# A change to a kernel

A Trainium2 kernel in Tile. Each change is traced through the code before it is run; then its result is given, and at the end why.

## The inputs

From the reference program:

~~~python
D_MODEL = 1024
BATCH = 1
SEQ = 256
DEPTH = 4
CTX_LEN = 256
GRID_W = 64
N_MIXERS = 3
MIXER_POOL = 0
MIXER_SSM = 1
MIXER_NAT = 2
N_POOL_LAYERS = (DEPTH + 2) // 3
N_SSM_LAYERS = (DEPTH + 1) // 3
N_NAT_LAYERS = DEPTH // 3
POOL_WINDOWS = (2, 4, 8, 16)
POOL_GROUP = D_MODEL // len(POOL_WINDOWS)
SSM_GROUP = 16
SSM_GROUPS = D_MODEL // SSM_GROUP
SSM_STATE = 64
SSM_DT_MIN = 1e-3
SSM_DT_MAX = 1e-1
SSM_MAX_REAL = -1e-4
NAT_HEADS = 16
NAT_HEAD_DIM = D_MODEL // NAT_HEADS
NAT_ROWS = 8
NAT_COLS = 16
D_FF = 2816
FFN_CONV = 3
RMS_EPS = 1e-6
NEG_INF = -1e30
kernel_name = "hybrid_pool_s5_natten_dit"
~~~

The reference program's inputs, by name, type and shape:

~~~text
x: float32 [1, 256, 1024]
c: float32 [1, 1024]
ctx: float32 [1, 256, 1024]
c_ctx: float32 [1024]
norm1_g: float32 [4, 1024]
norm2_g: float32 [4, 1024]
ada_w: float32 [4, 1024, 6144]
ada_b: float32 [4, 6144]
ffn_w_up: float32 [4, 1024, 5632]
ffn_conv_w: float32 [4, 3, 5632]
ffn_conv_b: float32 [4, 5632]
ffn_w_down: float32 [4, 2816, 1024]
pool_w: float32 [2, 4, 256, 256]
pool_b: float32 [2, 1024]
pool_scale: float32 [2, 1024]
s5_a_re: float32 [1, 2, 64, 64]
s5_a_im: float32 [1, 2, 64, 64]
s5_log_dt: float32 [1, 2, 64]
s5_b_re: float32 [1, 2, 64, 64, 16]
s5_b_im: float32 [1, 2, 64, 64, 16]
s5_c_re: float32 [1, 2, 64, 16, 64]
s5_c_im: float32 [1, 2, 64, 16, 64]
s5_d: float32 [1, 1024]
s5_w1: float32 [1, 1024, 1024]
s5_b1: float32 [1, 1024]
s5_w2: float32 [1, 1024, 1024]
s5_b2: float32 [1, 1024]
nat_w_qkv: float32 [1, 1024, 3072]
nat_w_o: float32 [1, 1024, 1024]
nat_rpb: float32 [1, 16, 15, 31]
final_g: float32 [1024]
~~~

## The kernel

This version passes the check below. Parts that the changes do not touch are left out, as marked.

~~~python
from contextlib import ExitStack
from functools import partial
import numpy as np
import concourse.bass as bass
import concourse.tile as tile
from concourse import mybir
F32 = mybir.dt.float32
F32R = mybir.dt.float32r
BF16 = mybir.dt.bfloat16
I32 = mybir.dt.int32
AF = mybir.ActivationFunctionType
ALU = mybir.AluOpType
P = 128
D = 1024
KD = D // P
T = 256
# ... lines 17 to 20 left out
WINS = (2, 4, 8, 16)
PW = P + max(WINS) // 2
# ... lines 23 to 34 left out
class Net:
# ... lines 36 to 43 left out
    def act(self, out, in_, func, **kw):
        return self.nc.scalar.activation(out, in_, func, **kw)
    def mm(self, out, lhsT, rhs, start, stop):
        return self.nc.tensor.matmul(out, lhsT, rhs, start=start, stop=stop)
# ... lines 48 to 51 left out
    def bank(self, name, shape=(P, 512), i=None):
        if i is None:
            i = self.n_bank = 1 - self.n_bank
        return self.psm.tile(list(shape), F32, tag=f"misc{i}", name=name)
    def add_bg(self, gen):
        self.bg.append(gen)
    def later(self, n, fn):
        self.due.append((self.now + n, fn))
# ... lines 60 to 65 left out
    def tick(self, us):
        self.slot()
        self.credit = min(self.credit, 4.0) + us
        for g in list(self.bg):
            while self.credit > 0:
                c = next(g, None)
                if c is None:
# ... lines 73 to 77 left out
    def finish(self, gen=None):
        for g in list(self.bg):
            if gen is None or g is gen:
                for _ in g:
                    self.slot()
                self.bg.remove(g)
        if gen is None:
# ... lines 85 to 89 left out
        self.raw, self.ready = {}, {}
        self.third = None, 0, 0
    def _dma(self):
# ... lines 93 to 97 left out
        t = self.wp.tile([P, 2048], F32, tag="raw", name=f"raw{j}", bufs=self.rb)
        self.nc.sync.dma_start(t[:, :n], ap)
        self.raw[j] = (t, n)
        self.n_dma += 1
        return True
    def w_tile(self, x, j):
# ... lines 104 to 106 left out
        return self.wp.tile([P, 2048], F32R, tag=f"w{x}", name=f"w{x}{j}", bufs=self.wb)
    def prep_hi(self):
# ... lines 109 to 113 left out
        steps = [slice(x, min(n, x + 1024)) for x in range(0, n, 1024)]
        self.half = t, hi, steps
        for s in steps:
            self.act(hi[:, s], t[:, s], AF.Copy)
    def prep_lo(self):
        j = self.n_prep
        t, hi, steps = self.half
        lo = self.w_tile("lo", j)
        for s in steps:
# ... lines 123 to 126 left out
    def prep_parts(self):
# ... lines 128 to 133 left out
        for s in halves:
            self.act(hi[:, s], t[:, s], AF.Copy)
# ... lines 136 to 160 left out
    def consts(self):
# ... lines 162 to 169 left out
        for d in range(KD):
            nc.sync.dma_start(self.h[d], a["hT"][d])
            if d == 1:
                self.eye = load("eye", [P, P])
                self.turn = load("turn", [P, 20])
# ... lines 175 to 196 left out
    def ada_load(self, l, b0, nb, i, tag="ada"):
        kk = 4 // nb
        pool, bufs = (self.up_, self.u_bufs) if tag == "u8" else (self.wp, {"ada": 2, "raw": self.rb}.get(tag, self.wb))
        w = pool.tile([P, kk, nb * 512], F32, tag=tag, name=f"ada{l}_{b0}_{i}", bufs=bufs)
# ... lines 201 to 210 left out
    def ada_turn(self, l, b0, nb, ps, bank=1):
        row = self.tp.tile([P, 512], F32, tag="sq", name=f"adr{l}_{b0}", bufs=2)
        self.act(row, ps, AF.Copy)
        yield
        pt = self.bank(f"adt{l}_{b0}", [P, 4, nb, 2], bank)
        sel = self.turn[:, 0:8] if nb == 4 else self.turn[:, 8:12]
# ... lines 217 to 226 left out
    def ada_init(self, chunks, slots, acc=None):
        self.ada_todo = [(*c[:3], i) for c in chunks for i in range(KD * c[2] // 4)]
        self.ada_ws = []
        if acc:
            self.ada_gen = self.ada_vec(chunks, *acc)
            steps = sum(len(c[3]) * KD * c[2] // 4 + acc[2] for c in chunks)
        else:
            self.ada_gen = self.ada()
            steps = sum(2 + KD * c[2] // 4 for c in chunks)
        self.ada_steps = [steps, slots, 0, 0]
    def ada_vec(self, chunks, pool, bufs, wait, lag):
        for l, b0, nb, engines in chunks:
            kk = 4 // nb
            n = 512 * nb
            sums = [pool.tile([P, 2048], F32, tag="u8" if pool is self.up_ else "ada_s", name=f"ads{l}_{b0}_{c}", bufs=bufs)
                    for c in range(len(engines))]
            for i in range(KD // kk):
                self.ada_ahead()
                w = self.ada_ws.pop(0)[1]
                for c, eng in enumerate(engines):
                    for k in range(kk):
                        x, y = self.cT[:, i * kk + k, c:c + 1], sums[c][:, n * k:n * k + n]
                        if i == 0:
                            self.act(y, w[:, k], AF.Copy, scale=x)
                        elif eng == "V" or eng == "M" and i < 2:
                            self.stt(y, w[:, k], x, y, ALU.mult, ALU.add)
                        else:
# ... lines 254 to 256 left out
                            self.act(t, w[:, k], AF.Copy, scale=x)
# ... lines 258 to 265 left out
    def ada_sum(self, l, b0, nb, sums, bank=1):
        ps = self.bank(f"adp{l}_{b0}", i=bank)
# ... lines 268 to 271 left out
        turn = self.ada_turn(l, b0, nb, ps, bank)
        next(turn)
        self.later(1, lambda: next(turn))
# ... lines 275 to 279 left out
    def ada_slot(self):
        st = self.ada_steps
        st[2] += 1
        while (st[3] + 1) * st[1] <= st[2] * st[0]:
            st[3] += 1
            if next(self.ada_gen, True):
                break
    def ada_ahead(self, n=2):
        while self.ada_todo and len(self.ada_ws) < n:
            c = self.ada_todo.pop(0)
            self.ada_ws.append((c, self.ada_load(*c)))
    def ada(self):
        while self.ada_ws or self.ada_todo:
            self.ada_ahead()
            l, b0, nb, _ = self.ada_ws[0][0]
            ps = self.bank(f"adp{l}_{b0}", i=1)
# ... lines 296 to 299 left out
            turn = self.ada_turn(l, b0, nb, ps)
            for hold in (True, False):
                next(turn)
                yield hold
    def start(self, tp, limit):
# ... lines 305 to 308 left out
        tiles, banks = {}, {}
# ... lines 310 to 312 left out
        def mm(b0, *js):
            for i in js:
                if i == 0:
                    banks[b0] = self.bank(f"adp0_{b0}", i=int(b0 == 4))
                self.ada_mm(banks[b0], nbs[b0], i, tiles.pop((b0, i)))
        def turn(b0):
            return self.ada_turn(0, b0, nbs[b0], banks[b0], int(b0 == 4))
        def steps(n):
            for _ in range(n):
                next(params)
        params = self.s5_params(tp)
        steps(1)
        es = ExitStack()
        pp = es.enter_context(self.tc.tile_pool(name="pool0", bufs=1))
        win = pp.tile([P, 4, 2 * PW], F32, tag="win", name="win")
        all1 = pp.tile([P, P], F32, tag="all1", name="all1")
        self.nc.gpsimd.memset(all1, 1.0)
        pm = es, pp, None, win
        self.pool_win(pm)
        load(0, 0, 1, 2, 3)
        self.consts2()
        load(0, 4, 5)
        ht = [self.wp.tile([P, 2, KD * P], F32, tag="wlo", name=f"ht{i}", bufs=self.wb) for i in range(2)]
        ht = [ht[t // 2][:, t % 2] for t in range(4)]
        hps = {}
        def flip(t, ds):
            for d in ds:
                if d % 4 == 0:
                    hps[t, d // 4] = ((self.psa, "acc") if d and t < 2 else (self.psu, "up"))[0].tile(
                        [P, 4, P], F32, tag="acc" if d and t < 2 else "up", name=f"hp{t}{d}")
                self.nc.tensor.transpose(hps[t, d // 4][:, d % 4], self.h[d][:, t * P:(t + 1) * P], self.eye)
        self.sq_pe_start(LC)
        for d in range(KD):
            self.sq_pe_sq(d, False)
# ... lines 347 to 354 stand in the diff
            for t in range(2, 4) if dh else ():
                flip(t, range(4, KD))
            for t in range(4):
                ps = hps.pop((t, dh)).rearrange("p d t -> p (d t)")
                o = ht[t][:, 512 * dh:512 * dh + 512]
                if t % 2:
# ... lines 361 to 366 stand in the diff
        self.pool_w(0, pm)
        mm(0, 1, 2)
        load(4, 0)
        ys = self.up_tiles("py", F32, 2 * T)
# ... lines 371 to 381 stand in the diff
                xs = slice(d * P, (d + 1) * P)
# ... lines 383 to 394 stand in the diff
                    u = us[d][:, c * T:(c + 1) * T]
                    self.act(u, ys[d][:, c * T:(c + 1) * T], AF.Copy, scale=self.gs[0][:, c, 0, d:d + 1])
                    self.stt(u, ew[:, d // 2], self.mod(0, 0, c, d), u, ALU.mult, ALU.add)
        pzs = {}
        def pool_z(*ds):
            for d in ds:
                g, i = divmod(d, 2)
                ps = pzs[d] = bank6(d, f"pz{d}")
                for k in range(2):
                    c0 = (2 * g + k) * T + i * P
                    self.mm(ps, pm[2][:, c0:c0 + P], us[2 * g + k], k == 0, k == 1)
        def pool_out(*ds):
            for d in ds:
                ps = pzs.pop(d)
                for c in LC:
                    cs = slice(c * T, (c + 1) * T)
                    self.act(ps[:, cs], ps[:, cs], AF.Identity, bias=self.pbs[:, 1, c, d:d + 1],
                             scale=self.pbs[:, 0, c, d:d + 1])
                self.nc.vector.tensor_add(self.h[d], self.h[d], ps)
                if d:
                    self.sq_pe_sq(d - 1, d % 2 == 0)
        pool_y(0)
        mm(0, 3)
        pool_y(1)
        mm(0, 4)
        load(4, 1)
        load(4, 2)
        pool_y(2)
        mm(0, 5)
        load(4, 3)
        pool_y(3)
        mm(0, 6)
        mm(0, 7)
# ... lines 428 to 434 stand in the diff
        pool_y(4)
# ... lines 436 to 442 stand in the diff
        mm(4, 2)
        load(6, 1)
        load(6, 2)
        pool_y(7)
        steps(1)
        pool_u(4, 5)
        pool_z(0)
        mm(4, 3)
        load(6, 3)
        t = turn(4)
        next(t)
        pool_u(6, 7)
        load(6, 4, 5, 6)
        pool_z(1)
        next(t)
        self.pool_bias(0, 0, LC, pm)
        self.sq_pe_start(LC, 1)
        pool_z(2)
        pool_out(0)
        mm(6, 0)
        load(6, 7)
        pool_z(3)
        pool_out(1)
        steps(1)
        mm(6, 1)
        self.limit = limit
        self._fill_dma()
        self.consts3()
        pool_z(4)
        pool_out(2)
        steps(1)
        pool_z(5)
        pool_out(3)
        steps(1)
        self.sq_pe_add(0)
        pool_z(6)
        pool_out(4)
        steps(1)
        self.sq_pe_add(1)
        pool_z(7)
        pool_out(5)
        steps(1)
        mm(6, 2)
        self.sq_pe_add(2)
        mm(6, 3)
        self.sq_pe_add(3)
        pool_out(6)
        steps(1)
        mm(6, 4)
        self.sq_pe_add(4)
        pool_out(7)
        self.sq_pe_sq(KD - 1, True)
        es.close()
        mm(6, 5)
        self.sq_pe_add(5)
        mm(6, 6)
# ... lines 499 to 527 stand in the diff
        self.sq_acc, self.sq_conds, self.sq_last = None, conds, None
    def tok(self, conds=None):
        conds = self.sq_conds if conds is None else conds
        return slice(min(conds) * T, (max(conds) + 1) * T)
    def sq(self, d):
        s = self.tok()
        n = s.stop - s.start
        q = self.tp.tile([P, 2 * T], F32, tag="sq", name="sq", bufs=2)
        for x in range(0, n, n if d < KD - 1 else T):
            y = min(n, x + T) if d == KD - 1 else n
            self.act(q[:, x:y], self.h[d][:, s.start + x:s.start + y], AF.Square)
        if d == 0:
            self.sq_acc = q
        elif d < KD - 1:
            if d == 1:
                self.sq_sum = self.tp.tile([P, 2 * T], F32, tag="sqa", name="sqa", bufs=1)
            self.nc.gpsimd.tensor_add(self.sq_sum[:, :n], self.sq_acc[:, :n], q[:, :n])
            self.sq_acc = self.sq_sum
        else:
            self.sq_last = q
    def warm(self, func):
        self.act(self.tp.tile([P, 1], F32, tag="warm", name="warm", bufs=1), self.eps, func)
    def sq_pe_start(self, conds, bank=0):
        self.sq_conds = conds
        self.ssq = self.bank("ssq", i=bank)
        self.sqs = {}
    def sq_eps(self, ps):
        for j in range((self.tok().stop - self.tok().start) // P):
            self.mm(ps[32 * j:32 * j + 32, :P], self.ones, self.eps_d.to_broadcast([P, P]), True, False)
    def sq_pe_sq(self, d, vector):
        s = self.tok()
        n = s.stop - s.start
        tag, bufs = ("sqa", 1) if d % 3 == 2 else ("sq", 2)
        q = self.sqs[d] = self.tp.tile([P, 2 * T], F32, tag=tag, name="sq", bufs=bufs)[:, :n]
# ... lines 562 to 583 left out
    def rstd_col(self):
        ps, self.ssq = self.ssq, None
        x = self.rsqrt(ps, P)
        pc = self.bank("rsc", [P, 4], 1)
        self.mm(pc, x, self.turn[:, 0:8:2], True, True)
# ... lines 589 to 591 left out
    def rstd(self, bank=0, also=lambda: None, apart=False):
        n = self.tok().stop - self.tok().start
        ng = n // P
        ps, self.ssq = self.ssq, None
        if ps is None:
            ps = self.bank("ssq", i=0)
# ... lines 598 to 605 left out
        if apart:
            rs = [self.psa.tile([P, T], F32, tag="acc", name="rstd"), self.bank("rstd", [P, T], bank)]
# ... lines 608 to 610 left out
        rb = self.rb_all = self.bank("rstd", i=bank)
# ... lines 612 to 637 left out
    def ffn(self, l, conds, after, adas=()):
# ... lines 639 to 644 left out
        if adas is not None:
# ... lines 646 to 648 left out
        if l:
# ... lines 650 to 654 left out
            next(parts, None)
            uh, ul = self.new_u(n)
            self.split_mod(l, 1, conds, r, uh, ul, range(2))
            next(parts, None)
# ... lines 659 to 662 left out
        def conv():
            while pend:
# ... lines 665 to 680 left out
                taps.append((f, *ts))
        def gate():
            while taps:
# ... lines 684 to 686 left out
                gated.append((f, tv))
        def halve():
            while gated:
# ... lines 690 to 692 left out
                self.act(hi[:, :n], tv, AF.Copy)
# ... lines 694 to 706 left out
        def pair(f):
            self.ada_ahead()
            if f == 0:
                lag = (4, 8, 3, 3)[l]
                ws = [self.take()]
                for k in range(KD + lag):
                    if k < KD:
                        up(0, ws[0], k)
                    if k >= lag:
                        up(1, ws[1], k - lag)
                    if k == 0:
                        for ds in {0: ((2, 4), (4, 6), (6, KD)), 1: ((2, KD),)}.get(l, ((2, 3), (3, 6), (6, KD))):
                            self.split_mod(l, 1, conds, r, uh, ul, range(*ds))
                            next(parts, None)
                        next(parts, None)
                        ws.append(self.take())
                        if not full:
                            self._prep()
            elif f > 1:
                ws = self.take()
                for k in range(KD):
                    up(f, ws, k)
            if full:
                self.ahead()
                conv()
            else:
                flow()
                if f == 0:
                    pend.append((f, *first.pop(f)))
                    conv()
                self.ahead()
            if f in first:
                pend.append((f, *first.pop(f)))
            self.ada_slot()
            self.tick(3.8 if full else 0.6)
            if full:
                if f == NF - 1:
                    conv()
                    self._prep()
                gate()
                halve()
        def down(part, last):
# ... lines 749 to 775 left out
            for d in range(KD):
# ... lines 777 to 790 left out
                if last and d == KD - 2 and l != 2 and self.n_use == self.n_prep < self.limit:
                    parts = self.prep_parts()
                    for _ in range(3):
                        next(parts, None)
# ... lines 795 to 798 left out
                if last:
# ... lines 800 to 802 left out
                    if d == KD - 1:
                        for _ in parts:
# ... lines 805 to 812 left out
        for part, (f0, f1) in enumerate(PARTS):
            last = part == len(PARTS) - 1
            for f in range(*ups(l, part)):
                pair(f)
            if last:
                for _ in self.ada_gen:
# ... lines 819 to 823 left out
    def pool_load(self, l):
        es = ExitStack()
        pp = es.enter_context(self.tc.tile_pool(name=f"pool{l}", bufs=1))
        w = (pp.tile([P, 2048], F32, tag="pw", name="pw") if l else
             self.wp.tile([P, 2048], F32, tag="raw", name="pw", bufs=self.rb))
        return es, pp, w, pp.tile([P, 4, 2 * PW], F32, tag="win", name="win")
    def pool_w(self, l, pm):
        self.nc.sync.dma_start(pm[2], self.a["poolw"][l // 3])
    def pool_win(self, pm):
        self.nc.sync.dma_start(pm[3], self.a["win"])
# ... lines 834 to 843 left out
    def pool_z(self, conds, pm, us, gp):
        for t in range(self.tok(conds).start // P, self.tok(conds).stop // P):
# ... lines 846 to 853 left out
            self.act(z, ps, AF.Copy)
# ... lines 855 to 859 left out
    def pool_y(self, conds, pm, ds, also=lambda: None):
        for d in ds:
# ... lines 862 to 865 left out
            for c in conds:
                o = ps[:, c * T:(c + 1) * T]
                za, zb = self.pz[2 * c, gp][:, xs], self.pz[2 * c + 1, gp][:, xs]
                w = pm[3][:, d // 2]
                self.mm(o[:, :PW], za, w[:, :PW], True, False)
                self.mm(o[:, T - PW:PW], zb, w[:, PW:3 * PW - T], False, True)
                self.mm(o[:, PW:], zb, w[:, 3 * PW - T:], True, True)
# ... lines 873 to 878 left out
            self.nc.vector.tensor_add(hc, hc, q[:, self.tok(conds)])
            if d > 0:
                self.sq_pe_sq(d - 1, d % 4)
            if d > 2:
                self.sq_pe_add(d - 3)
        if ds[-1] == KD - 1:
            self.sq_pe_sq(KD - 1, True)
            also()
            for d in range(KD - 3, KD):
                self.sq_pe_add(d)
            pm[0].close()
    def s5_params(self, tp):
        nc, a, sp = self.nc, self.a, self.sp
        G, V = nc.gpsimd, nc.vector
        n = 64
        dt_ = lambda nm, sh: self.tc.dram_tile(sh, F32, name=nm)
        self.dB = dt_("s5dB", [KD, P, 2, 4, 2, 2, 64])
        self.dC = dt_("s5dC", [KD, P, 2, 2, 512])
        self.dK = dt_("s5dK", [KD, P, 8, 128])
        self.dR = dt_("s5dR", [KD, P, 2, 2, 4, 64])
        self.dA = dt_("s5dA", [8, 2, 32, 2, 2, 64])
        raw = tp.tile([P, 3, n], F32, tag="s5raw", name="s5raw")
        G.dma_start(raw, a["s5a"])
        self.s5pw = pw = sp.tile([P, 2, 8, n], F32, tag="s5pw", name="s5pw")
        self.s5lo = lo = sp.tile([P, 2, 8, n], F32, tag="s5lo", name="s5lo")
        self.s5hi = hi = sp.tile([P, 2, 4, n], F32, tag="s5hi", name="s5hi")
        self.s5ap = ap = tp.tile([P, 2, 8, n], F32, tag="s5ap", name="s5ap")
        self.s5r8 = self.cp.tile([P, n], F32, tag="s5r8", name="s5r8")
        self.s5dm = sp.tile([P, 16], F32, tag="s5dm", name="s5dm")
        self.s5d = sp.tile([P, KD], F32, tag="s5d", name="s5d")
        G.dma_start(self.s5dm, a["dmask"])
        G.dma_start(self.s5d, a["s5d"])
        G.memset(hi[:, 0, 0], 1.0)
# ... lines 912 to 917 stand in the diff
        def ts(in_, s1, op0, s2=None, op1=None, out=None):
            out = new() if out is None else out
            if op1 is None:
                V.tensor_scalar(out, in_, s1, None, op0=op0)
            else:
                V.tensor_scalar(out, in_, s1, s2, op0=op0, op1=op1)
            return out
        def tt(x, y, op, out=None):
            out = new() if out is None else out
            V.tensor_tensor(out, x, y, op=op)
            return out
        def fused(x, s1, y, op0, op1):
            out = new()
            self.stt(out, x, s1, y, op0, op1)
            return out
        def rnd(x, scale):
            y = ts(x, scale, ALU.mult)
            ts(y, 12582912.0, ALU.add, out=y)
            return ts(y, 12582912.0, ALU.subtract, out=y)
        def reduce(x, kk, parts):
            r = x
            for c in parts:
                r = fused(kk, -c, r, ALU.mult, ALU.add)
            return r
        def poly(r, cs):
            p = ts(r, cs[0], ALU.mult)
            for c in cs[1:-1]:
                self.stt(p, p, c, r, ALU.add, ALU.mult)
            return ts(p, cs[-1], ALU.add, out=p)
        def exp(x):
            kk = rnd(x, 1.4426950408889634)
            r = reduce(x, kk, (0.693359375, -2.12194440e-4))
            p = poly(r, [1.0 / 5040, 1.0 / 720, 1.0 / 120, 1.0 / 24, 1.0 / 6, 0.5, 1.0, 1.0])
            ts(kk, -126.0, ALU.max, 127.0, ALU.min, out=kk)
# ... lines 952 to 963 stand in the diff
            ore, oim = o if isinstance(o, tuple) else (o[:, 0], o[:, 1])
            V.tensor_sub(ore, t[:, 0], u[:, 0])
            V.tensor_add(oim, t[:, 1], u[:, 1])
        def csq(o, x):
            t = pair()
            V.tensor_mul(t, x, x)
            V.tensor_sub(o[:, 0], t[:, 0], t[:, 1])
            self.stt(o[:, 1], x[:, 0], 2.0, x[:, 1], ALU.mult, ALU.mult)
        lim = raw[:, 1]
        dt = tp.tile([P, n], F32, tag="s5dt", name="s5dt")
        V.tensor_copy(dt, exp(raw[:, 2]))
        th = tt(lim, dt, ALU.mult)
        kq = rnd(th, 0.6366197723675814)
        r = reduce(th, kq, (1.5703125, 4.837512969970703e-4, 7.54978995489188e-8))
        z = tt(r, r, ALU.mult)
        sn = poly(z, [2.7557319e-6, -1.98412698e-4, 8.33333333e-3, -1.66666667e-1, 1.0])
        tt(sn, r, ALU.mult, out=sn)
        yield
        cs = poly(z, [-2.7557319e-7, 2.48015873e-5, -1.38888889e-3, 4.16666667e-2, -0.5, 1.0])
        q4 = rnd(kq, 0.25)
        k2 = fused(q4, -4.0, kq, ALU.mult, ALU.add)
        ksq = tt(k2, k2, ALU.mult)
        sw = ts(ksq, 1.0, ALU.is_equal)
        ev = ts(sw, -1.0, ALU.mult, 1.0, ALU.add)
        sg = ts(ksq, -0.5, ALU.mult, 1.0, ALU.add)
        tt(ev, sg, ALU.mult, out=ev)
        od = tt(sw, k2, ALU.mult)
        w1 = tp.tile([P, 2, 1, n], F32, tag="s5w1", name="s5w1")
        tt(tt(ev, cs, ALU.mult), tt(od, sn, ALU.mult), ALU.subtract, out=w1[:, 0, 0])
        tt(tt(ev, sn, ALU.mult), tt(od, cs, ALU.mult), ALU.add, out=w1[:, 1, 0])
        wp = tp.tile([P, 2, 1, n], F32, tag="s5wp", name="s5wp")
        for c in range(2):
            V.tensor_copy(wp[:, c, 0].rearrange("p (m d j) -> p m d j", d=2, j=4),
# ... lines 997 to 999 left out
        ts(raw[:, 0], -1e-4, ALU.min, out=lre[:, 0, 0])
        ts(lim, -1.0, ALU.mult, out=lre[:, 1, 0])
        er = tp.tile([P, n], F32, tag="s5er", name="s5er")
        xr = tt(lre[:, 0, 0], dt, ALU.mult)
        V.tensor_copy(er, exp(xr))
        A = lambda i, j=None: ap[:, :, i - 1:(j or i + 1) - 1]
        V.tensor_mul(ap[:, :, 0], w1[:, :, 0], er[:, None].to_broadcast([P, 2, n]))
        csq(A(2), A(1))
        cmul(A(3, 5), A(1, 3), A(2))
        cmul(A(5, 9), A(1, 5), A(4))
        yield
        r2 = tt(er, er, ALU.mult)
        r4 = tt(r2, r2, ALU.mult)
        tt(r4, r4, ALU.mult, out=self.s5r8)
        den = tp.tile([P, n], F32, tag="s5den", name="s5den")
        tt(tt(lre[:, 0, 0], lre[:, 0, 0], ALU.mult), tt(lim, lim, ALU.mult), ALU.add, out=den)
        V.reciprocal(den, den)
        f0 = tp.tile([P, 2, 1, n], F32, tag="s5f", name="s5f0", bufs=2)
        f1 = tp.tile([P, 2, 1, n], F32, tag="s5f", name="s5f1", bufs=2)
        V.tensor_copy(f1[:, 1, 0], ap[:, 1, 0])
        ts(ap[:, 0, 0], -1.0, ALU.add, out=f1[:, 0, 0])
        cmul(f0, f1, lre)
        V.tensor_mul(f0[:, :, 0], f0[:, :, 0], den[:, None].to_broadcast([P, 2, n]))
        yield
        V.tensor_copy(pw[:, 0, 0], f0[:, 0, 0])
        ts(f0[:, 1, 0], -1.0, ALU.mult, out=pw[:, 1, 0])
        for i, j in ((1, 5), (5, 8)):
            m = j - i
            t, u = pair(m), pair(m)
            re, im = (f0[:, c:c + 1].to_broadcast([P, 2, m, n]) for c in range(2))
            V.tensor_mul(t, A(i, j), re)
            V.tensor_mul(u, A(i, j)[:, ::-1], im)
            V.tensor_sub(pw[:, 0, i:j], t[:, 0], u[:, 0])
# ... lines 1033 to 1047 stand in the diff
        for k in range(4):
            self.mm(ps[:64, k], self.s5ap[:, c, 4 * kh + k], self.eye, True, True)
        yield
        t = self.tp.tile([P, 4, 2, 64], F32, tag="t", name="s5ft", bufs=3)
        for dr in range(2):
            x = slice(32 * dr, 32 * dr + 32)
            n0 = 4 * (kh if dr else 1 - kh)
            self.act(t[x].rearrange("q n g p -> q n (g p)"), ps[x] if dr else ps[x][:, ::-1], AF.Copy)
            self.nc.sync.dma_start(self.dA[n0:n0 + 4, dr, :, c].rearrange("n q g p -> q n (g p)"),
                                   t[x].rearrange("q n g p -> q n (g p)"))
        yield
    def s5_phases(self, m):
        G = self.nc.gpsimd
        rt = self.sp.tile([P, 2, 8, 64], F32, tag="s5ct", name="s5rt", bufs=2)
        tmp = self.sp.tile([P, 8, 4, 16], F32, tag="s5gt", name="s5rv", bufs=1)[:, :, :, :8]
        shape = [P, 8, 4, 8]
        cols = slice(8 * m, 8 * m + 8)
        lo, hi = self.s5lo, self.s5hi
        lv = [lo[:, i, :, cols].rearrange("p k c -> p c k")[:, :, None].to_broadcast(shape) for i in range(2)]
        hv = [hi[:, i, :, cols].rearrange("p k c -> p c k")[:, :, :, None].to_broadcast(shape) for i in range(2)]
        for o, (i, j), op in ((0, (0, 1), ALU.subtract), (1, (1, 0), ALU.add)):
            half = rt[:, o, :, 32:]
            out = half.rearrange("p c (a b) -> p c a b", b=8)
            G.tensor_tensor(out, hv[0], lv[i], op=ALU.mult)
            G.tensor_tensor(tmp, hv[1], lv[j], op=ALU.mult)
            G.tensor_tensor(out, out, tmp, op=op)
            G.tensor_scalar(rt[:, o, :, 0:32][:, :, ::-1], half, 1.0 - 2.0 * o, None, op0=ALU.mult)
        G.memset(rt[:, :, :, 63:64], 0.0)
        G.dma_start(self.dR[m].rearrange("p c d j n -> p (c d j n)"), rt.rearrange("p c d n -> p (c d n)"))
    def s5_tables(self):
        nc, a, sp = self.nc, self.a, self.sp
        todo = [(m, dr, hf) for m in range(KD) for dr in range(2) for hf in range(2)]
        self.s5in, self.s5bc, self.s5kb = [], [], {}
        def load(i):
            if i < len(todo):
                m, dr, hf = todo[i]
                p0 = 4 * m + 2 * hf
                if hf == 0:
                    ct = sp.tile([P, 2, 4, 16], F32, tag="s5bc", name="s5bc", bufs=2)
                    nc.sync.dma_start(ct, a["s5c"][:, :, dr, p0:p0 + 4])
                    bd = sp.tile([P, 2, 4, 2, 16], F32, tag="s5bd", name="s5bd", bufs=2)
                    nc.sync.dma_start(bd, a["s5bd"][:, :, dr, p0:p0 + 4])
                    self.s5bc.append((ct, bd))
                bt = sp.tile([P, 2, 2, 128], F32, tag="s5bt", name="s5bt", bufs=3)
                src = a["s5bT"][:, dr, p0:p0 + 2]
                nc.sync.dma_start(bt, bass.AP(tensor=src.tensor, offset=src.offset,
                                              ap=[[src.ap[0][0], 16], [0, 8], [1, 512]]))
                fa = sp.tile([P, 2, 2, 128], F32, tag="s5fl", name="s5fl", bufs=2)
                src = self.dA[:, dr, p0:p0 + 2]
                nc.sync.dma_start(fa, bass.AP(tensor=src.tensor, offset=src.offset,
                                              ap=[[0, 16], [src.ap[0][0], 8], [1, 512]]))
                self.s5in.append((bt, fa))
# ... lines 1100 to 1105 stand in the diff
            self.s5_piece(m, dr, hf)
            if i % 4 == 2:
                self.s5_phases(i // 4)
            if i == 28:
                self.s5_loads(("b0", "c0"))
            yield -2.0
        for _ in range(4):
            yield -0.1
        self.sp = None
        self.s5room.close()
        self.s5pre = self.s5room.enter_context(self.tc.tile_pool(name="s5pre", bufs=1, side="right"))
        self.s5_loads(("r2", "b3", "k2"))
    def s5_states(self, m, dr):
        nc, sp = self.nc, self.sp
        G = nc.gpsimd
        c0 = 32 * dr + 4 * m
        bc, bd = self.s5bc.pop(0)
        tg = sp.tile([P, 4, 8, 16], F32, tag="s5gt", name="s5gt", bufs=1)
        ct = sp.tile([P, 2, 4, 8, 16], F32, tag="s5ct", name="s5ct", bufs=2)
        idx = slice(None) if dr == 0 else slice(None, None, -1)
        shape = [P, 4, 8, 16]
        cre, cim = (bc[:, i][:, :, None].to_broadcast(shape) for i in range(2))
        pr, pi = (self.s5pw[:, i, :, c0:c0 + 4][:, idx].rearrange("p n j -> p j n")[:, :, :, None].to_broadcast(shape)
                  for i in range(2))
        for o, x, y, op in ((0, (cre, pr), (cim, pi), ALU.add), (1, (cre, pi), (cim, pr), ALU.subtract)):
            G.tensor_tensor(ct[:, o], *x, op=ALU.mult)
            G.tensor_tensor(tg, *y, op=ALU.mult)
            G.tensor_tensor(ct[:, o], ct[:, o], tg, op=op)
        self.s5now = bd, ct
    def s5_piece(self, m, dr, hf):
        nc, sp, V = self.nc, self.sp, self.nc.vector
        bT, fa = self.s5in.pop(0)
        ba = bT
        tv = sp.tile([P, 2, 2, 128], F32, tag="s5vt", name="s5vt", bufs=1)
# ... lines 1140 to 1144 left out
        def products():
# ... lines 1146 to 1150 left out
            if dr == 0:
                self.s5kb[m] = self.bank(f"s5kb{m}", [P, 2, 8, 16], 0)
# ... lines 1153 to 1160 left out
        def fold():
            kb = self.s5kb.pop(m)
            kk = sp.tile([P, 15, 16], F32, tag="s5kk", name=f"s5kk{m}", bufs=1)
            self.act(kk[:, 8:15], kb[:, 0, 1:8], AF.Copy)
            self.act(kk[:, 0:8], kb[:, 1], AF.Copy)
# ... lines 1166 to 1174 left out
    def s5_load(self, what, m):
# ... lines 1176 to 1179 left out
        if what != "U":
            tag = S5HOME[f"{what}{m}"]
            pool, bufs = (self.s5pre, 1) if tag[0] == "x" else (self.wp, self.wb)
# ... lines 1183 to 1202 left out
    def s5_ahead(self, d):
# ... lines 1204 to 1214 left out
        slot = lambda nm: self.up_.tile([P, 4 * 2 * T], F32, tag="u8", name=nm, bufs=self.u_bufs)
# ... lines 1216 to 1219 left out
        for c in range(2):
            self.act(us[:, :, d % 2, 32 * (1 - c):32 * (1 - c) + 32],
                     self.h[d][:, c * T:(c + 1) * T].rearrange("p (c s) -> p s c", s=8), AF.Copy,
# ... lines 1223 to 1234 left out
    def s5_mixer(self, l):
# ... lines 1236 to 1240 left out
        pp = self.s5pool = scans.enter_context(self.tc.tile_pool(name="s5m", bufs=1))
        dG = [self.tc.dram_tile([P, 8, 128], F32, name=f"s5dG{i}") for i in range(4)]
        rts, ys = [], []
        for i in range(2):
            ys.append([pp.tile([P, n], F32, tag=f"y{n}{i}", name=f"y{n}{i}", bufs=1) for n in (1028, 1024)])
# ... lines 1246 to 1248 left out
        rs = pp.tile([P, 2, 32], F32, tag="rs", name="rs")
        v = self.tp.tile([P, 2, 32, 8], F32, tag="t", name="rsm", bufs=3)
        V.tensor_mul(v, self.rb_all.rearrange("p (c t s) -> p c t s", c=2, s=8)[:, ::-1],
                     self.turn[:, 12:20][:, None, None, :].to_broadcast([P, 2, 32, 8]))
        V.tensor_reduce(rs, v, axis=mybir.AxisListType.X, op=ALU.add)
        rs = rs.rearrange("p c t -> p (c t)")
        for i in range(2):
            rts.append([])
            for d in range(2):
# ... lines 1258 to 1260 left out
                rts[i].append(t)
# ... lines 1262 to 1270 left out
        def v_mm(m):
# ... lines 1272 to 1275 left out
            vps[m] = [self.psu.tile([P, 2, 4, 64], F32, tag="up", name=f"v{m}_{dr}") for dr in range(2)]
# ... lines 1277 to 1283 left out
        def decay(m):
            if m >= KD:
                return
            for d in range(2):
                cols = self.s5r8[:, 32 * d + 4 * m:32 * d + 4 * m + 4]
                self.act(rts[m % 2][d][:, :, :, 1:], cols[:, None, :, None].to_broadcast([P, 2, 4, 63]), AF.Copy)
        def turned(m):
            if m < KD:
                sn = self.s5tab["r", m][:, 1]
                self.act(signs[m % 2][:, :, 0], sn, AF.Copy)
                self.act(signs[m % 2][:, :, 1], sn, AF.Copy, scale=-1.0)
        def scan(m):
            cs = self.s5tab.pop(("r", m))[:, 0][:, :, None].to_broadcast([P, 2, 2, 256])
            sn = signs[m % 2]
            g = pp.tile([P, 2, 2, 256], F32, tag="g", name="g", bufs=2)
            vs = [v.rearrange("p c j n -> p c (j n)") for v in vps.pop(m)]
            xs = []
            for v, d in zip(vs, range(2)):
                x = self.tp.tile([P, 2, 256], F32, tag="sq", name="x2", bufs=2)
                V.tensor_mul(x, v[:, ::-1], sn[:, d])
                xs.append(x)
# ... lines 1305 to 1318 left out
        def z_mm(m):
# ... lines 1320 to 1324 left out
            pss = [self.psa.tile([P, 4, 64], F32, tag="acc", name=f"z{m}_{g2}") for g2 in range(2)]
# ... lines 1326 to 1348 left out
        sp = {}
        def split_hi(mp):
            if mp % 2 == 0:
                for x in "hl":
                    sp[x] = self.up_.tile([P, 4, 8, 64], F32R, tag="u8", name=f"g{x}{mp}", bufs=self.u_bufs)
            for i in range(2):
                hi, lo = (sp[x][:, 2 * (mp % 2) + i] for x in "hl")
                self.act(hi, gt[mp // 2][:, :, mp % 2, i], AF.Copy)
                gh.append(hi.rearrange("p t c -> p (t c)"))
                gl.append(lo.rearrange("p t c -> p (t c)"))
# ... lines 1359 to 1372 left out
        def glu_mm(dp, kh, ws, ds=(0, 1)):
            wh, wl = ws
            for i in ds:
                for k in range(4):
                    for w in range(2):
                        c0 = ((i * 4 + k) * 2 + w) * P
                        if kh == 0 and k == 0:
                            nm = f"glu{dp}{i}{w}"
                            pss[2 * dp + i, w] = (self.psu.tile([P, 512], F32, tag="up", name=nm) if dp % 2 == 0 or dp == 3 and i else
                                                  self.psa.tile([P, 512], F32, tag="acc", name=nm) if i == 0 else
                                                  self.bank(nm))
# ... lines 1384 to 1403 left out
        def step(x, m, fn):
            fn(m)
# ... lines 1406 to 1482 left out
    def nat_mixer(self, l):
# ... lines 1484 to 1486 left out
        pp = es.enter_context(self.tc.tile_pool(name="nat", bufs=1))
# ... lines 1488 to 1490 left out
        for ds in ((0, 3), (3, 5), (5, 7), (7, 8)):
            self.split_mod(l, 0, LC, r, uh, ul, range(*ds))
            next(parts, None)
        for _ in parts:
            pass
        v = pp.tile([P, 4, D], F32, tag="v", name="v")
        BIAS = 6
        biases = [pp.tile([P, 2 * T], F32, tag=f"bias{i}", name=f"bias{i}") for i in range(BIAS)]
# ... lines 1499 to 1503 left out
        qh, ql, kk = ([pp.tile([P, 2, n], F32R, tag=f"{x}{i}", name=f"{x}{i}") for i in range(3)]
# ... lines 1505 to 1511 left out
        for vh in range(2):
            pss = [self.psu.tile([P, 512], F32, tag="up", name=f"v{vh}{t}") if vh == 0 else
                   self.psa.tile([P, 512], F32, tag="acc", name=f"v{vh}{t}") if t < 2 else self.bank(f"v{vh}{t}")
# ... lines 1515 to 1526 left out
            for t in range(4):
                self.act(v[:, t, 512 * vh:512 * vh + 512], pss[t], AF.Copy)
        self.warm(AF.Exp)
        oh, ol = [], []
        for x, o in (("h", oh), ("l", ol)):
            t = self.wp.tile([P, KD, T], F32R, tag="ada", name=f"o{x}", bufs=2)
            o.extend(t[:, j] for j in range(KD))
        def keys(b):
            def key_parts(i):
                t = kk[(2 * b + i) % 3]
                for x, xs in enumerate(half):
                    self.act(t[xs, x], ks[i][xs], AF.Copy)
                for x, xs in enumerate(half):
                    V.tensor_sub(t[half[1 - x], x], ks[i][xs], t[xs, x].bitcast(F32))
            def query_parts():
                for i in range(2):
                    m = (2 * b + i) % 3
                    for x, xs in enumerate(half):
                        for ys in half:
                            self.act(qh[m][ys, x], qs[i][xs], AF.Copy, scale=HD ** -0.5)
# ... lines 1547 to 1556 left out
            for i in range(2):
                ks.append(self.bank(f"k{b}{i}"))
# ... lines 1559 to 1567 left out
            ps = self.bank(f"q{b}", [P, 2, T])
# ... lines 1569 to 1580 left out
        def score(n, i):
            g, qt = divmod(i, 2)
            ps = self.psu.tile([P, 512], F32, tag="up", name=f"s{n}_{i}")
# ... lines 1584 to 1589 left out
            st = pp.tile([P, 4], F32, tag="st", name="st", bufs=6)
# ... lines 1591 to 1594 left out
            exps.append((p, st, nc.gpsimd if j % 2 and n < N - 1 else V))
# ... lines 1596 to 1601 left out
        def turn(n, i):
            g, qt = divmod(i, 2)
            if qt == 0:
                pts[n, g] = pp.tile([P, 4, T], F32, tag="pt", name="pt", bufs=4)
            p = probs.pop((n, i))
            ps = (self.psu.tile([P, 4, P], F32, tag="up", name=f"pt{n}_{i}") if n < N - 3 else
                  self.bank(f"pt{n}_{i}", [P, 4, P]))
            for kt in range(4):
                nc.tensor.transpose(ps[:, kt], p[:, kt * P:(kt + 1) * P], self.eye)
            self.act(pts[n, g][:, :, qt * P:(qt + 1) * P], ps, AF.Copy)
        def value(n, kt):
# ... lines 1613 to 1618 left out
            if kt == 3:
                o = ots.pop(n)
                self.act(oh[n], o[:, :T], AF.Copy)
                V.tensor_sub(ol[n], o[:, :T], oh[n].bitcast(F32))
        N = HEADS // 2
        def attend(n):
            for i in range(4):
                if n == N:
                    norm()
                if 0 < n <= N:
                    turn(n - 1, i)
# ... lines 1630 to 1636 left out
        for b in range(N // 2):
            units = [u for n in (2 * b - 2, 2 * b - 1) if b for u in (attend(n),)]
            done, total = 0, TOT[b]
            for j, _ in enumerate(keys(b)):
                if b == N // 2 - 1 and j > 7:
                    parts = parts if j > 8 else self.prep_parts()
                    next(parts, None)
                while units and (done + 1) * 12 <= (j + (b > 1)) * total:
                    if next(units[0], 0) == 0:
# ... lines 1646 to 1648 left out
            for u in units:
                for _ in u:
                    pass
        for _ in parts:
# ... lines 1653 to 1656 left out
        for n in (N - 2, N - 1):
            for _ in attend(n):
# ... lines 1659 to 1661 left out
        steps = iter([(k, i) for k in range(KD - 2) for i in range(2)])
        parts = self.prep_parts()
        for n in (N, N + 1):
            for j, _ in enumerate(attend(n)):
                if n == N + 1 or j > 5:
                    next(parts, None)
                for k, i in steps:
# ... lines 1669 to 1672 left out
        for b in range(4):
# ... lines 1674 to 1676 left out
            if b == 3:
                parts = self.prep_parts()
                for _ in range(3):
                    next(parts, None)
            steps = [(k, i) for k in range(0 if b else KD - 2, KD) for i in range(2)]
            for k, i in steps if b < 3 else sorted(steps, key=lambda x: x[1]):
# ... lines 1683 to 1689 left out
        for _ in parts:
# ... lines 1691 to 1707 left out
    def run(self):
        tc, nc, a = self.tc, self.nc, self.a
        with ExitStack() as es:
            pool = lambda n, **k: es.enter_context(tc.tile_pool(name=n, **k))
            self.cp = pool("cp", bufs=1)
            self.wp = pool("wp", bufs=1)
# ... lines 1714 to 1733 left out
            self.sp = self.s5room.enter_context(tc.tile_pool(name="s5t", bufs=1, side="right"))
            with tc.tile_pool(name="s5p", bufs=1) as tp:
# ... lines 1736 to 1770 left out
            for gp in range(2):
                self.pool_z(LO, pm, us, gp)
                next(self.ada_gen)
# ... lines 1774 to 1781 left out
    def ffn_blocks(self, l):
        up, dn, res = self.a["wup"], self.a["wdn"], []
        for part, (f0, f1) in enumerate(PARTS):
            res += [up[l, f] for f in range(*ups(l, part))]
            for d in range(0, KD, 2):
                res.append(dn[l, d // 2, :, 2 * f0 * P:2 * f1 * P])
# ... lines 1788 to 1801 left out
def _layouts(i):
# ... lines 1803 to 1823 left out
    turn = np.zeros((P, 20), f)
    turn[np.arange(P), 12 + np.arange(P) % 8] = 1
    for j in range(4):
        for c in range(2):
            turn[32 * j + c, 2 * j + c] = 1
            turn[32 * j + c, 8 + 2 * (j % 2) + c] = 1
    o["turn"] = turn
    t = np.arange(T)
    win = np.zeros((4, T, T), f)
    for gi, w in enumerate(WINS):
        lo, hi = np.clip(t - w // 2, 0, T - 1), np.clip(t + w - 1 - w // 2, 0, T - 1)
        win[gi] = ((t[:, None] >= lo) & (t[:, None] <= hi)) / (hi - lo + 1) - np.eye(T)
    o["win"] = con(np.transpose(np.concatenate([win[:, :P, :PW], win[:, P:, T - PW:]], 2), (1, 0, 2)))
# ... lines 1837 to 1886 left out
~~~

## The check

Each version is built for the chip and then run in the instruction-level simulator with its race detector on. The run must end, and the outputs must be finite and agree with the reference within bounds. A version can fail by a data race, a semaphore race, a deadlock, NaN or inf, wrong values, a read of memory that it has not written, or a refusal by the build. The simulator fills memory that was never written with NaN and refuses most reads of bytes that still belong to an earlier tile. Tile gives a tile its slot at its first write; tiles of one tag take their slots in the order in which the code first writes them, while other ready work may be reordered; a deadlock over slots is found when the kernel is built. The race detector takes semaphore waits and drains, with what follows from them, as order. Queue order serves between TensorE's matmuls and transposes, except in the row-tile case below; on another engine it does not order a compute instruction's write after an earlier compute instruction's read, whatever the distance. It also counts as data races, when nothing orders them, two engines on one PSUM bank and 32-partition quadrant, reads included; two matmuls from different row tiles of one tiling mode into one bank and quadrant; and two Pool instructions in which different Q7 cores both read or both write the same 16 partitions, the cores being counted from each operand's start partition. A wait on an engine's compute instruction covers its earlier compute instructions. Most reads of SBUF or PSUM bytes last written under another tensor's name are refused, padding included.

## Change 1, to the kernel above

~~~diff
--- before.py
+++ after.py
@@ -347,8 +347,20 @@
             self.sq_pe_add(d)
             for t in range(4 if d < 4 else 2):
                 flip(t, (d,))
+        def windows(o, za, zb, g):
+            w = win[:, g]
+            self.mm(o[:, :PW], za, w[:, :PW], True, False)
+            self.mm(o[:, T - PW:PW], zb, w[:, PW:3 * PW - T], False, True)
+            self.mm(o[:, PW:], zb, w[:, 3 * PW - T:], True, True)
+        ew = pp.tile([P, 4, T], F32, tag="ew", name="ew")
+        def pool_e(i):
+            ps = self.bank(f"ew{i}", i=1)
+            for g in range(2):
+                windows(ps[:, g * T:(g + 1) * T], all1, all1, 2 * i + g)
+            self.act(ew[:, 2 * i:2 * i + 2].rearrange("p g t -> p (g t)"), ps, AF.Copy)
         load(0, 6)
         steps(1)
+        pool_e(0)
         mm(0, 0)
         rc = self.rstd_col()
         for dh in range(2):
@@ -361,6 +373,7 @@
                     self.nc.vector.tensor_scalar(o, ps, rc[:, t:t + 1], None, op0=ALU.mult)
                 else:
                     self.act(o, ps, AF.Copy, scale=rc[:, t:t + 1])
+        pool_e(1)
         steps(3)
         load(0, 7)
         pm = es, pp, pp.tile([P, 2048], F32, tag="pw", name="pw"), win
@@ -371,11 +384,6 @@
         def bank6(i, nm):
             return (self.psa.tile([P, 512], F32, tag="acc", name=nm) if i % 3 == 2 else
                     self.psu.tile([P, 512], F32, tag="up", name=nm))
-        def windows(o, za, zb, g):
-            w = win[:, g]
-            self.mm(o[:, :PW], za, w[:, :PW], True, False)
-            self.mm(o[:, T - PW:PW], zb, w[:, PW:3 * PW - T], False, True)
-            self.mm(o[:, PW:], zb, w[:, 3 * PW - T:], True, True)
         def pool_y(*ds):
             for d in ds:
                 ps = bank6(d, f"py{d}")
@@ -383,12 +391,6 @@
                 for c in LC:
                     windows(ps[:, c * T:(c + 1) * T], ht[2 * c][:, xs], ht[2 * c + 1][:, xs], d // 2)
                 self.act(ys[d], ps, AF.Copy)
-        ew = pp.tile([P, 4, T], F32, tag="ew", name="ew")
-        def pool_e(i):
-            ps = bank6(i, f"ew{i}")
-            for g in range(2):
-                windows(ps[:, g * T:(g + 1) * T], all1, all1, 2 * i + g)
-            self.act(ew[:, 2 * i:2 * i + 2].rearrange("p g t -> p (g t)"), ps, AF.Copy)
         def pool_u(*ds):
             for d in ds:
                 for c in LC:
@@ -428,7 +430,6 @@
         load(6, 0)
         t = turn(0)
         next(t)
-        pool_e(0)
         next(t)
         us = self.up_tiles("pu", F32, 2 * T)
         pool_u(0, 1)
@@ -436,7 +437,6 @@
         mm(4, 0)
         pool_u(2)
         pool_y(5)
-        pool_e(1)
         mm(4, 1)
         pool_u(3)
         pool_y(6)
@@ -499,29 +499,26 @@
         for d in range(6, KD):
             self.sq_pe_add(d)
         fat = [self.s5_fat(j) for j in range(4)]
+        t = turn(6)
         def also():
-            for g in fat[:2]:
-                next(g)
+            mm(6, 7)
+            next(t)
+            next(fat[0])
         r = self.rstd(1, also=also, apart=True)
-        for g in fat[:2]:
-            next(g)
-        mm(6, 7)
-        steps(5)
         parts = self.prep_parts()
         next(parts)
-        t = turn(6)
         next(t)
-        next(fat[2])
+        for g in fat[1:]:
+            next(g)
         next(parts)
-        next(t)
-        next(fat[3])
         uh, ul = self.new_u()
         self.split_mod(0, 1, LC, r, uh, ul, range(2))
-        for g in fat[2:]:
+        for g in fat:
             next(g)
         next(parts)
         next(parts)
         self.pre = r, uh, ul, parts
+        self.s5rest = params
     def mod(self, l, ch, c, d):
         return self.mods[l][:, c, 8 * ch + d:8 * ch + d + 1]
     def sq_start(self, conds):
@@ -912,6 +909,7 @@
         G.memset(hi[:, 1, 0], 0.0)
         yield
         k = [0]
+        late = []
         def new(dt=F32):
             k[0] += 1
             return tp.tile([P, n], dt, tag="s5x", name=f"s5x{k[0]}", bufs=14)
@@ -952,12 +950,14 @@
             e = new(I32)
             V.tensor_scalar(e, kk, 127.0, 8388608.0, op0=ALU.add, op1=ALU.mult)
             return tt(p, e.bitcast(F32), ALU.mult)
-        def pair(m=1):
+        def pair(m=1, i=0):
             k[0] += 1
+            if late:
+                return sp.tile([P, 2, 4, n], F32, tag=("s5vt", "s5gt")[i], name=f"s5y{k[0]}", bufs=1)[:, :, :m]
             return self.tp.tile([P, 2, 4, n], F32, tag="t", name=f"s5y{k[0]}", bufs=3)[:, :, :m]
         def cmul(o, x, y):
             m = x.shape[2]
-            t, u = pair(m), pair(m)
+            t, u = pair(m), pair(m, 1)
             re, im = (y[:, i:i + 1].to_broadcast([P, 2, m, n]) for i in range(2))
             V.tensor_mul(t, x, re)
             V.tensor_mul(u, x[:, ::-1], im)
@@ -1033,15 +1033,19 @@
             self.stt(pw[:, 1, i:j], t[:, 1], -1.0, u[:, 1], ALU.mult, ALU.subtract)
         yield
         new_w = lambda i: tp.tile([P, 2, 1, n], F32, tag="s5w", name=f"s5w{i}", bufs=4)
-        w2, w8, w16, w32 = (new_w(i) for i in (2, 8, 16, 32))
+        w2, w8 = (new_w(i) for i in (2, 8))
         L = lambda i, j=None: lo[:, :, i:(j or i + 1)]
         H = lambda i: hi[:, :, i:i + 1]
-        for fn in (lambda: csq(w2, wp), lambda: csq(L(0), w2), lambda: csq(w8, L(0)), lambda: cmul(L(1), L(0), w8),
+        w16, w32 = H(2), H(3)
+        fns = (lambda: csq(w2, wp), lambda: csq(L(0), w2), lambda: csq(w8, L(0)), lambda: cmul(L(1), L(0), w8),
                    lambda: csq(w16, w8), lambda: cmul(L(2, 4), L(0, 2), w16), lambda: csq(w32, w16),
                    lambda: cmul(L(4, 8), L(0, 4), w32), lambda: csq(H(1), w32), lambda: csq(H(2), H(1)),
-                   lambda: cmul(H(3), H(2), H(1))):
+                   lambda: cmul(H(3), H(2), H(1)))
+        for fn in fns:
             fn()
             yield
+            if not late and fn is fns[5]:
+                late.append(1)
     def s5_fat(self, j):
         c, kh = divmod(j, 2)
         ps = self.psu.tile([P, 4, P], F32, tag="up", name="s5fat")
@@ -1100,6 +1104,8 @@
         load(0)
         yield -0.5
         for i, (m, dr, hf) in enumerate(todo):
+            for _ in range(3 if i < 2 else 0):
+                next(self.s5rest, None)
             load(i + 1)
             if hf == 0:
                 self.s5_states(m, dr)
~~~

### Trace

1. The diff, hunk by hunk.
- Hunk 1: `windows`, the `ew` tile and `pool_e` are defined earlier. `pool_e` now uses `self.bank(..., i=1)`, tag misc1, and `pool_e(0)` is issued before `mm(0, 0)`.
- Hunk 2: `pool_e(1)` comes after the `ht` loop.
- Hunks 3 to 6: the old definitions and both old calls go, with their tags "up".
- Hunk 7: `mm(6, 7)` and the first `next(t)` of `turn(6)` move into `also()`, where the first step of `fat[0]` stays. `steps(5)` goes, fats 1 to 3 start together, and `self.s5rest = params` is set.
- Hunks 8 and 9: `late`, and `pair(m, i)` choosing `s5vt` or `s5gt` in `sp`.
- Hunk 10: w16 and w32 become `H(2)` and `H(3)` of `s5hi`, and `late` is set after fns[5].
- Hunk 11: `s5_tables` advances `s5rest` three times at i = 0 and at i = 1.

2. Names and inputs of the early `pool_e`. It reads `win` and `all1`. `self.pool_win(pm)` issues the DMA into `pm[3]`, which is `win`, and `gpsimd.memset(all1, 1.0)` stands before that; both precede hunk 1 in the code. `windows` uses the closure name `win`, already bound. `ew` is still a tile of `pp`, and `es.close()` comes after the last `pool_u`. Every name is bound before use.

3. What is live in misc1 at `pool_e(0)`? `sq_pe_start(LC)` takes bank 0. `mm(0, 0)` takes `i=int(b0 == 4)`, which is 0. So misc1 receives ew0, then `rsc` in `rstd_col`, then ew1, then adp0_4. Is `rc` still needed when ew1 is written, should `rc` point into PSUM? Its printed readers are the `tensor_scalar` and `act` lines of the `dh` loop, all before `pool_e(1)`. Each successor waits for its predecessor's readers, and none of those readers needs the successor, so there is no cycle. Tile orders PE against ACT on that bank through the tile's release. `i` is given explicitly, so `n_bank` does not flip.

4. Do the accumulation flags survive in a shared bank? PW = 128 + 8 = 136. For g = 0 the matmuls write 0:136 (start), 120:136 (no start), 136:256 (start). The Trainium skill's PSUM page says that `first_mm` clears the bits of the whole 2 KiB bank in the written quadrants, but not the data. The only non-start matmul, 120:136, directly follows the start that wrote 0:136, so its bits are set and it adds. For columns 0:120 and 136:256 nothing adds later. The g = 1 half repeats this at +256. Columns 0:512 are all written before `act` copies them. `ew` is complete in two calls, both before `pool_u(0, 1)`.

5. Removed calls: the old `bank6(0)` and `bank6(1)` both took "up" tiles. Their removal only frees slots earlier. `bank6` stays defined before `pool_y`. Nothing else waited on them.

6. Hunk 7, chunk 6. `t = turn(6)` evaluates `banks[6]`, set by the earlier `mm(6, 0)`. `also()` runs `mm(6, 7)`, the last of eight, and only then `next(t)`, whose `act(row, ps)` reads the finished sum. The second `next(t)` is before `split_mod(0, 1, ...)`, as before, so the modulation is produced before its use. Two nexts before, two now. `parts` still gets four.
Banks: adp0_6 and adt0_6 are misc0; `ssq` from `sq_pe_start(LC, 1)` and the second of the two `rstd` tiles are misc1, and the first `rstd` tile is in `psa`. No overlap.

7. Can `row` (tag "sq", bufs=2), now written inside `rstd`, block a tile there? The body of `rsqrt` is left out. `row` is released by the matmuls of `adt0_6`, which need misc0 and `row` but nothing from `rstd`. No cycle follows from the printed lines.

8. Four fat tiles of tag "up" are now open before any is read. How many slots has psu? The value matmuls of `nat_mixer` use four "up" tiles at once, `v0{t}` for t = 0..3, read only after the loop. Were a slot short, fat 3 would wait for ACT copies of fat 0, which need fat 0's own matmuls and a slot of tag `t`, but nothing from fat 3. Either way it progresses. Each fat gets its two nexts: j = 0 in `also` and the final loop, j = 1..3 in `fat[1:]` and the final loop. All of `dA` is still written before `s5_tables` loads it.
They read `s5ap`, whose last part is `cmul(A(5, 9), ...)`, an early params step.

9. How far has `params` gone when `start` ends? `steps` calls total 1+1+3 = 5, +1 after `pool_y(7)` = 6, then one after each of `pool_out(1)` to `pool_out(6)` = 12; the old `steps(5)` made 17. Printed yields are five before the fns and eleven in the loop, 16 in all. `next(params)` has no default, so the passing kernel needs at least 17 yields, and step 17 has to finish the last fn; one yield must sit in left-out lines 997 to 999. With six leading yields, nexts 7 to 12 run fns 0 to 5. The generator stops at the yield of fns[5], with `late` empty.

10. What runs later? On the next resume `fn is fns[5]` appends to `late`, so fn 6 already uses `sp`. At i = 0 fns 6, 7, 8 run; at i = 1 fns 9, 10, then exhaustion, taken by `next(self.s5rest, None)`. `s5_phases(0)` comes at i = 2 (`i % 4 == 2`), after every `lo` and `hi` write. `s5_states` reads `s5pw`, complete before the fns. The phases see full tables.

11. Does a late fn touch the closed pool `tp` (s5p)? fn 6 reads `w16 = H(2)` and writes `H(3)`; fn 7 reads `L(0, 4)` and `H(3)`; fn 8 writes `H(1)` from `H(3)`; fn 9 writes `H(2)`; fn 10 writes `H(3)`. w2, w8 and wp end with fns 0 to 4. `lo`, `hi` and the captured `sp` belong to s5t, open until the tail of `s5_tables`. No late access reaches a freed tile.

12. Does scratch use of `hi` destroy a value? H(2) holds w16 from fn 4, is last read as w16 in fn 6, and is overwritten in fn 9. H(3) holds w32 from fn 6, is read in fns 7 and 8, and is overwritten in fn 10. `csq` and `cmul` never have output equal to input. Slices are [P, 2, 1, 64], the same shape as the old `s5w` tiles, and the broadcasts to m = 2 and m = 4 expand a size-1 dimension. The final values are the same formulas as before.

13. Slots of the late pairs. `s5vt` is [P,2,2,128], 512 words; `s5gt` is 512 words; a pair is 2*4*64 = 512 words, so no growth. In `cmul`, t takes s5vt and u takes s5gt, so with bufs=1 the two live tiles do not compete. `csq` needs only t. Might fn 9's t collide with the `tv` of piece 0, whose `products` may be deferred? The write of fn 9 sits in the same stretch between yields as piece 1, which itself takes s5vt. Most of the lines 1140 to 1174 are left out; Tile makes the new first write wait for `tv`'s readers, and those readers do not depend on fns 9 or 10. `tg` of `s5_states` is read inside that call by Pool, and its release orders DVE's reuse.

14. Is `self.s5rest` set before use? It is read after `load(0)`, which needs `dA`, written by the fats just above the assignment. The tuple `fns` closes its parentheses, and `late` is bound before `pair` is called.

15. Weighing. No fault was found on any printed path. The riskiest new access is the late DVE work on s5vt, s5gt and `hi` after `tp` closes; it is closed by `w16, w32 = H(2), H(3)` with `late` set before fn 6, and by the six nexts before `s5_phases(0)`. What remains is hidden code in `rstd` and `s5_piece`. The forecast is that the version passes.

Verdict before the run: it passes the check (chance of passing: 86 in 100).

### Result

The version passed the check. It also gave the right result on a Trainium2 chip.

## Why change 1 passed

A near version deadlocked:

~~~text
DeadlockException: Deadlock detected!
Tile s5y58_1141 (needed by I-1143, InstTensorTensor from kernel.py::960) is waiting for a slot of tag 't' of pool 'tp' (bufs=3); all of that tag's slots are held by s5y57_1140, t_1124, t_1125.
Tile raw5_1231 (needed by I-1232, InstDMACopy from kernel.py::99) is waiting for a slot of tag 'raw' of pool 'wp' (bufs=2); all of that tag's slots are held by raw3_1007, raw4_1107.
If the tiles on a line above must be live at the same time, raise bufs= for their tag or give some of them another tag.
  line 1882, in kernel: with tile.TileContext(nc) as tc:
~~~

From that version to this one:

~~~diff
--- before.py
+++ after.py
@@ -910,4 +910,5 @@
         yield
         k = [0]
+        late = []
         def new(dt=F32):
             k[0] += 1
@@ -950,10 +951,12 @@
             V.tensor_scalar(e, kk, 127.0, 8388608.0, op0=ALU.add, op1=ALU.mult)
             return tt(p, e.bitcast(F32), ALU.mult)
-        def pair(m=1):
+        def pair(m=1, i=0):
             k[0] += 1
+            if late:
+                return sp.tile([P, 2, 4, n], F32, tag=("s5vt", "s5gt")[i], name=f"s5y{k[0]}", bufs=1)[:, :, :m]
             return self.tp.tile([P, 2, 4, n], F32, tag="t", name=f"s5y{k[0]}", bufs=3)[:, :, :m]
         def cmul(o, x, y):
             m = x.shape[2]
-            t, u = pair(m), pair(m)
+            t, u = pair(m), pair(m, 1)
             re, im = (y[:, i:i + 1].to_broadcast([P, 2, m, n]) for i in range(2))
             V.tensor_mul(t, x, re)
@@ -1035,10 +1038,13 @@
         H = lambda i: hi[:, :, i:i + 1]
         w16, w32 = H(2), H(3)
-        for fn in (lambda: csq(w2, wp), lambda: csq(L(0), w2), lambda: csq(w8, L(0)), lambda: cmul(L(1), L(0), w8),
+        fns = (lambda: csq(w2, wp), lambda: csq(L(0), w2), lambda: csq(w8, L(0)), lambda: cmul(L(1), L(0), w8),
                    lambda: csq(w16, w8), lambda: cmul(L(2, 4), L(0, 2), w16), lambda: csq(w32, w16),
                    lambda: cmul(L(4, 8), L(0, 4), w32), lambda: csq(H(1), w32), lambda: csq(H(2), H(1)),
-                   lambda: cmul(H(3), H(2), H(1))):
+                   lambda: cmul(H(3), H(2), H(1)))
+        for fn in fns:
             fn()
             yield
+            if not late and fn is fns[5]:
+                late.append(1)
     def s5_fat(self, j):
         c, kh = divmod(j, 2)
~~~

The easiest place to break was the scratch of the `s5_params` functions now run late. With `steps(5)` gone, the generator stops at the yield after `fns[5]`, and `next(self.s5rest, None)` resumes it in `s5_tables`. A late `cmul` holds two pairs at once.

In the near version both pairs came from tag `t`, `bufs=3`. The message shows all three slots held by `s5y57_1140`, `t_1124` and `t_1125`, while `s5y58_1141` waits. Counting from the near diff's header, `kernel.py::960` is `V.tensor_mul(u, x[:, ::-1], im)`. So `s5y57` is `t` and `s5y58` is `u` of one `cmul`, and `s5y57` cannot go before that `cmul` finishes. `t_1124` and `t_1125` are likely FFN tiles whose last readers are ordered behind this work; those lines are left out. The `raw5_1231` wait is likely downstream.

The line that keeps this version right is `tag=("s5vt", "s5gt")[i]` in `sp`, with `pair(m, 1)` for `u`. The two live pairs then sit in different single-slot tags, away from `t`. `late` is appended on the resume before `fns[6]`, so every function run in `s5_tables` uses them. Both tags already hold 512-word tiles, so space does not grow. The deciding rule, that a tile waits until a slot of its tag is free, comes from the message.

The trace in hindsight. Step 13 decided it: `t` and `u` of a late `cmul` take different tags, and a pair is 512 words, like the tiles already there. Steps 9 and 10 recount correctly: 12 nexts in `start`, six leading yields, `fns` 0 to 5 early, 6 to 8 at i = 0, 9 and 10 at i = 1.

The trace never named the danger the near run shows, tag `t` filled by tiles from outside `s5_params`. Step 9 inferred a yield in left-out lines; step 13 rested on the unseen body of `s5_piece`, and step 7 on the unseen `rsqrt`. The pass settles those doubts for the build and simulator, and the chip run gave the right result.

To carry over. When part of a generator is postponed into another phase, check for each scratch tag it takes which tiles of that phase already hold the slots, and whether one operation needs two slots at once.
